# Transformer layer: two attention branches, gated merge, MLP and layer norms

A Trainium2 kernel in raw Bass, and a series of changes to it. Each change is traced through the code, then its result is given.

One layer runs as five hand-written engine programs, of which SP's issues DMAs, ordered against each other by counting semaphores. In the projections and the MLP, each matmul operand is split into a high part (ACT copy) and a low part (DVE subtract, except half of `obl`, which Pool subtracts), and PE forms such a product as high×high, high×low and low×high in PSUM. Weights of the input, branch and up projections stream through two slots (`w_raw`, `w_hi`, `w_lo`), and in `product` slot s accumulates in banks 2s and 2s+1. After the output projection `mix`, DVE adds the residual and normalises eight 128-token tiles, Pool applies the affine part, and PE transposes each tile into the banks named by `H_BANK`. ACT and DVE then split these tiles into `hh` and `hl` for the up projection of the MLP.

## The inputs

The reference program's inputs, by name, type and shape:

~~~text
x: float32 [1, 1024, 1024]
w_in: float32 [1, 1024, 4120]
cmp_pos_k: float32 [1, 32, 64]
cmp_w1_k: float32 [1, 32, 64, 256]
cmp_w2_k: float32 [1, 256, 64]
cmp_pos_v: float32 [1, 32, 64]
cmp_w1_v: float32 [1, 32, 64, 256]
cmp_w2_v: float32 [1, 256, 64]
sink_logits: float32 [1, 8]
w_branch_a: float32 [1, 512, 1024]
w_branch_b: float32 [1, 512, 1024]
w_out: float32 [1, 1024, 1024]
ln1_g: float32 [1, 1024]
ln1_b: float32 [1, 1024]
w_up: float32 [1, 1024, 4096]
w_down: float32 [1, 4096, 1024]
ln2_g: float32 [1, 1024]
ln2_b: float32 [1, 1024]
~~~

## The kernel

This version passes the check below. Parts that the changes do not touch are left out, as marked.

~~~python
from contextlib import ExitStack
import numpy as np
import concourse.bass as bass
from concourse import mybir
F32 = mybir.dt.float32
F32R = mybir.dt.float32r
ALU = mybir.AluOpType
ACT = mybir.ActivationFunctionType
P = 128
SEQ = 1024
D_MODEL = 1024
HEAD_DIM = 64
HEADS = 8
KV = 2
R = HEADS // KV
CMP_LEN = 32
CMP_STRIDE = 16
CMP_HIDDEN = 4 * HEAD_DIM
SWA_WINDOW = 128
NSA_WINDOW = 512
D_FF = 4 * D_MODEL
LN_EPS = 1e-5
MASKED = 2.0 ** 100
ALPHA = 2.0 ** 0.25
QB = SEQ // P
KT = D_MODEL // P
HALF = 512
CB = 64
CT = CMP_LEN * HEAD_DIM // P
BRANCHES = 3
CHUNK = 2
CHUNKS = D_FF // (CHUNK * P)
KVW = KV * HEAD_DIM
COL_QA = 0
COL_KC = HEADS * HEAD_DIM
COL_VC = COL_KC + KVW
COL_KS = COL_VC + KVW
COL_VS = COL_KS + KVW
COL_KW = COL_VS + KVW
COL_VW = COL_KW + KVW
COL_GA = COL_VW + KVW
COL_QB = COL_GA + BRANCHES * HEADS
COL_KB = COL_QB + HEADS * HEAD_DIM
COL_VB = COL_KB + KVW
COL_GATE_A = COL_VB + KVW
COL_GATE_B = COL_GATE_A + D_MODEL
SLOPES = [2.0 ** (-8.0 * (i + 1) / (2 * HEADS)) for i in range(2 * HEADS)]
GATES = 2 * D_MODEL // P
TURNS = {"swa": 1, "nsa": 3}
PT_RING = 4
EAGER = {"sums": 0.14, "stage_high": -0.22}
HANDOVER = 0.15
GELU_IN = (2.0 / np.pi) ** 0.5
def mixer(u):
    return "swa" if u["kind"] == "swa" else "nsa"
def at_least(engine, sem, count):
    if not (isinstance(count, int) and count <= 0):
        engine.wait_ge(sem, count)
# ... lines 59 to 90 left out
        u["segs"] = [s for segs in u["parts"] for s in segs]
        u["first_of_step"] = kind != "wc"
        u["last_of_step"] = kind != "slc"
        step += u["last_of_step"]
        units.append(u)
    return units, step, seg, block
def attention_orders(units, mixer, q_free, score_free, block_free):
    def cost(kind, u, i):
        if kind in ("scores", "maxima", "exp", "scale"):
            keys = [s["keys"] for s in u["parts"][i]]
            return {"scores": sum(2 * max(0.11, n / 2400) for n in keys), "maxima": sum(0.07 + n / 960 for n in keys),
                    "exp": sum(0.31 + n / 1200 for n in keys), "scale": sum(0.25 + n / 1200 for n in keys)}[kind]
        return {"stage_high": 0.85, "stage_low": 0.85, "sinks": 0.1, "sums": 0.08, "turn": 0.43, "high": 0.5,
                "low": 0.62, "weigh": 0.43, "out_low": 0.5, "out": 0.7, "split_high": 1.0, "split_low": 1.15,
                "branch_high": 1.0, "branch_low": 1.15,
                "gate_piece": 1.3, "gate_out": 1.1}[kind]
    engines = {"pe": ("weigh", "turn", "scores", "gate_piece"),
               "act": ("split_high", "gate_out", "out_low", "high", "exp", "stage_high"),
               "dve": ("split_low", "out", "low", "sums", "stage_low", "maxima"),
               "pool": ("scale", "sinks")}
    if mixer == "nsa":
        engines = {"pe": ("turn", "weigh", "scores"),
                   "act": ("out_low", "high", "exp", "stage_high", "branch_high"),
                   "dve": ("out", "low", "sums", "maxima", "stage_low", "branch_low"), "pool": ("scale",)}
    steps = [u for u in units if u["first_of_step"]]
    parts = [(u, i) for u in units for i in range(len(u["parts"]))]
    blocks = [(u, i) for u in units for i in range(len(u["blocks"]))]
    swa = [u for u in units if u["kind"] == "swa"]
    ends_of_step = [u for u in units if u["last_of_step"]]
    work = {"stage_high": [(u, 0) for u in steps], "stage_low": [(u, 0) for u in steps],
            "out_low": [(u, 0) for u in ends_of_step], "out": [(u, 0) for u in ends_of_step], "sinks": [(u, 0) for u in swa],
            **{k: parts for k in ("scores", "maxima", "exp", "sums", "scale")},
            **{k: blocks for k in ("turn", "high", "low", "weigh")}, "gate_piece": [(None, n) for n in range(GATES * KT)],
            "gate_out": [(None, b) for b in range(GATES)],
            "split_high": [(None, b) for b in range(GATES + 2)], "split_low": [(None, b) for b in range(GATES + 2)]}
    turns = TURNS[mixer]
    if mixer == "swa":
        ends = {kind: [0.0] * (2 if kind.startswith("split") else 0) for kind in work}
        work = {kind: [x for x in items if x[0] is None or x[0]["kind"] == "swa"] for kind, items in work.items()}
    else:
        ends = {kind: [0.0] * sum(x[0] is None or x[0]["kind"] == "swa" for x in items) for kind, items in work.items()}
        work.update(branch_high=[(None, 0)], branch_low=[(None, 0)])
        ends.update(branch_high=[], branch_low=[])
# ... lines 134 to 167 left out
def layer(nc, x, w_in, pos_k, w1_k, w2_k, pos_v, w1_v, w2_v, sinks, w_branch_a, w_branch_b, w_out,
# ... lines 169 to 172 left out
    def sb(name, at, shape, dt=F32):
        return nc.alloc_sbuf_tensor_at(name, shape, dt, offset=base + int(at * kb_))
    def sem(name):
        return ctx.enter_context(nc.semaphore(name))
# ... lines 177 to 257 left out
    gates_dram = nc.dram_tensor("gates", [2, KT, P, SEQ], F32, kind="Internal").ap()
# ... lines 259 to 262 left out
    ps = ctx.enter_context(nc.psum_tensor("ps", [P, 8, HALF], F32))
    def wide(bank):
        return ps[:, bank:bank + 2, :].rearrange("p a b -> p (a b)")
    def score_row(part):
        first, banks = score_bank[part]
        return ps[:, first:first + banks, :].rearrange("p a b -> p (a b)")
    def tiles(bank):
        return ps[:, bank:bank + 2, :].rearrange("p a (b c) -> p (a b) c", c=P)
    SCORE_BANKS = {"swa": (4, 5), "nsa": (0, 1, 2, 3)}
    TURN_BANKS = {"swa": (6,), "nsa": (4, 5, 6)}
    OUT_BANK = 7
    HIDDEN_BANK, SMALL_BANK = 6, 7
    POS_BANK = 3
    H_BANK = (4, 6, 2, 4, 6, 4, 6, 4)
    Y_BANK = ((0, 2), (4, 6))
    const_ready = sem("const_ready")
    window_masks_ready = sem("window_masks_ready")
    masks_ready = sem("masks_ready")
    pool_step = sem("pool_step")
    small_in = sem("small_in")
    sinks_in = sem("sinks_in")
    cmp_w_in = sem("cmp_w_in")
    x_in = [sem(f"x_in{i}") for i in range(4)]
    x_turned = [sem(f"x_turned{i}") for i in range(2)]
    xh_ready = [sem(f"xh_ready{i}") for i in range(2)]
# ... lines 288 to 406 left out
    SWA_STEPS = sum(u["kind"] == "swa" for u in units)
    SWA_BLOCKS = sum(len(u["blocks"]) for u in units if u["kind"] == "swa")
    SWA_SEGS = sum(len(u["segs"]) for u in units if u["kind"] == "swa")
    def probs(u):
        return {"swa": p_swa[u["step"] % 2], "slc": p_slc, "wc": p_wc}[u["kind"]]
    def slope(u, s):
        return float(SLOPES[(0 if u["kind"] == "swa" else HEADS) + R * u["g"] + s["r"]])
    def turn_bank(u, t):
        return TURN_BANKS[mixer(u)][t % TURNS[mixer(u)]]
    def query_scale(u, r):
        return float(np.float32(-HEAD_DIM ** -0.5 / slope(u, {"r": r})))
    def table(u, s):
        if s["what"] == "cmp":
            return t_cmp[:, u["qb"], :]
        t = {"slc": t_slc, "win": t_win, "swa": t_swa}[s["what"]]
        return t[:, s["table0"]:s["table0"] + s["keys"]]
    def heads_out(u):
        return qb_ if u["kind"] == "swa" else qa
    W_COLS = ([COL_QB, COL_QB + P, COL_KB, COL_VB, COL_QB + 2 * P, COL_QB + 3 * P]
              + [col + j * P for j in range(KT) for col in (COL_GATE_A, COL_GATE_B)]
              + [COL_KC, COL_VC] + [COL_QA + j * P for j in range(4)] + [COL_KS, COL_VS, COL_KW, COL_VW, COL_GA])
    GATE_USE = 3
    NSA_USE = GATE_USE + KT
    UP_USE = ((len(W_COLS) + 1) // 2, len(W_COLS) // 2)
    def wait_taken(engine, slot, uses):
        if GATE_USE < uses <= NSA_USE:
            engine.wait_ge(gate_copied[slot], uses - GATE_USE)
        elif uses > 0:
            engine.wait_ge(product_taken[slot], uses if uses <= GATE_USE else uses - KT)
    SHIFTED_BY_POOL = QB - 1
    def columns(w, col):
        return w[0, :, bass.ds(col, P)].rearrange("(k p) c -> p k c", p=P)
    block = ctx.enter_context(nc.Block())
    @block.sync
    def _(sp):
        def load_x(n, slot, tile, loaded, used):
            at_least(sp, used[slot], n)
            sp.dma_start(x_raw[slot][:, :], x[0, bass.ds(tile * P, P), :]).then_inc(loaded[slot], 16)
        def load_w(slot, n, src):
            at_least(sp, w_lo_ready[slot], n)
            sp.dma_start(w_raw[slot][:, :, :], src).then_inc(w_loaded[slot], 16)
        def load_row(slot, n, src):
            at_least(sp, row_lo_ready[slot], n)
            sp.dma_start(row_raw[slot][:, :], src).then_inc(row_loaded[slot], 16)
        def load_block(b):
            load_w(b % 2, b // 2, columns(w_in, W_COLS[b]))
# ... lines 453 to 464 left out
        def store_gates(j):
            for side in range(2):
                sp.wait_ge(gate_copied[side], j + 1)
                sp.dma_start(gates_dram[side, j, :, :], gate_raw[side][:, :]).then_inc(gate_stored[side], 16)
# ... lines 469 to 487 left out
        def load_branches(j):
            slot = j % 2
            for side, w in enumerate((w_branch_a, w_branch_b)):
                sp.dma_start(w_raw[slot][:, 4 * side:4 * side + 4, :], columns(w, j * P)).then_inc(wb_loaded[slot], 16)
        def load_gates(j):
            for side in range(2):
                sp.dma_start(sg[j % 2][:, side, :], gates_dram[side, j, :, :]).then_inc(gates_back[j % 2], 16)
        for j in (1, 0):
            sp.wait_ge(w_lo_ready[j], UP_USE[j])
            load_branches(j)
        sp.wait_ge(values_done, BLOCKS)
# ... lines 499 to 536 left out
        for t in range(QB):
            if t < SHIFTED_BY_POOL:
                sp.wait_ge(out_ready, t + 1)
            else:
                sp.wait_ge(late_out_ready, t - SHIFTED_BY_POOL + 1)
            sp.dma_start(out[0, t * P:(t + 1) * P, :], acc[:, t, :]).then_inc(stored, 16)
        sp.wait_ge(stored, 16 * QB)
    @block.gpsimd
    def _(pool):
        pool.memset(ident[:, :], 0.0).then_inc(pool_step, 1)
        pool.wait_ge(pool_step, 1)
        pool.affine_select(out=ident[:, :], in_=ident[:, :], pattern=[[-1, P]], compare_op=ALU.not_equal,
                           fill=1.0, base=0, channel_multiplier=1).then_inc(const_ready, 1)
        pool.memset(eps[:, :], LN_EPS).then_inc(const_ready, 1)
        pool.memset(seen[:, :], 1.0).then_inc(pool_step, 1)
        for kind in range(2):
            pool.memset(cx[kind][:, :, :, CB - 1:CB], 0.0).then_inc(pool_step, 1)
        pool.wait_ge(pool_step, 2)
        pool.affine_select(out=seen[:, :], in_=seen[:, :], pattern=[[0, 1]], compare_op=ALU.is_ge,
                           fill=0.0, base=-(CMP_LEN - 1), channel_multiplier=1).then_inc(const_ready, 1)
        for t, back in ((t_swa, P), (t_win, NSA_WINDOW)):
            pool.iota(t[:, :], [[-1, back + P]], base=back, channel_multiplier=1,
                      allow_small_or_imprecise_dtypes=True).then_inc(window_masks_ready, 1)
        for n, (t, back) in enumerate(((t_swa, P), (t_win, NSA_WINDOW))):
# ... lines 561 to 566 left out
        def place_sinks(u):
            at_least(pool, probs_turned, u["buffer_free"])
            keys = u["parts"][0][0]["keys"]
            pool.tensor_copy(probs(u)[:, :, keys], sink_neg[:, R * u["g"]:R * (u["g"] + 1)]).then_inc(sinks_placed, 1)
        def scale_probs(u, part):
            pool.wait_ge(scale_ready, u["part0"] + part + 1)
            for s in u["parts"][part]:
                row = probs(u)[:, s["r"], s["at"]:s["at"] + s["keys"]]
# ... lines 575 to 589 left out
        for kind in range(2):
            for g in range(KV):
                seq = kcs[2 * kind + g][:, :].rearrange("p (c t two) -> p two t c", t=CT // 2, two=2)
                for late in range(2):
                    rows = slice(late * CT // 2, (late + 1) * CT // 2)
                    pos = posT[:, kind * CT + late * CT // 2:kind * CT + (late + 1) * CT // 2]
                    pool.tensor_tensor(cx[kind][:, rows, g, 0:CB - 1], seq[:, 0, :, late:late + CB - 1],
                                       pos.unsqueeze(2).to_broadcast([P, CT // 2, CB - 1]),
                                       ALU.add).then_inc(cx_ready, 1)
        pool.wait_ge(product_done[0], UP_USE[0])
        pool.iota(t_slc[:, :], [[-1, SEQ + P]], base=SEQ, channel_multiplier=1,
                  allow_small_or_imprecise_dtypes=True).then_inc(masks_ready, 1)
# ... lines 602 to 617 left out
        def norm_affine(t):
            pool.wait_ge(normed, t + 1)
            pool.tensor_tensor(acc[:, t, :], acc[:, t, :], ln_g[:, :], ALU.mult).then_inc(ln_scaled, 1)
            pool.wait_ge(ln_scaled, t + 1)
            pool.tensor_tensor(acc[:, t, :], acc[:, t, :], ln_b[:, :], ALU.add).then_inc(ln_done, 1)
# ... lines 623 to 638 left out
    def _(act):
        def split_x(n, slot, tile):
            act.wait_ge(x_turned[slot], n + 1)
            act.activation(xh[:, :, bass.ds(tile * P, P)], tiles(4 + 2 * slot), ACT.Copy).then_inc(xh_ready[slot], 1)
        def split_w(slot, n):
            act.wait_ge(w_loaded[slot], (n + 1) * 16)
            at_least(act, product_done[slot], n)
            act.activation(w_hi[slot][:, :, :], w_raw[slot][:, :, :], ACT.Copy).then_inc(w_hi_ready[slot], 1)
# ... lines 647 to 650 left out
        def keys_high(what, slot, n):
            act.wait_ge(product_done[slot], n + 1)
            for g in range(KV):
                rows = slice(g * HEAD_DIM, (g + 1) * HEAD_DIM)
# ... lines 655 to 657 left out
        def values_high(what, i):
            act.wait_ge(v_turned, i + 1)
            for g in range(KV):
                act.activation(v_hl[what][:, :, g, 0:HEAD_DIM], tiles(4)[:, :, g * HEAD_DIM:(g + 1) * HEAD_DIM],
                               ACT.Copy).then_inc(v_hi_ready, 1)
        def product_out(dst, slot, n):
            act.wait_ge(product_done[slot], n + 1)
            act.activation(dst, wide(2 * slot), ACT.Copy).then_inc(product_taken[slot], 1)
        split_w(0, 1)
        product_out(qb_[:, 0, :], 0, 0)
# ... lines 668 to 703 left out
        def outputs_low(u):
            act.wait_ge(values_done, u["block0"] + len(u["blocks"]))
            at_least(act, o_ready, 2 * u["step"])
            act.activation(o_sum[mixer(u)][0:HEAD_DIM, :, :],
                           ps[HEAD_DIM:P, OUT_BANK, :].rearrange("p (r q) -> p r q", r=R),
                           ACT.Copy).then_inc(o_low_ready, 1)
        def branch_high(slot, i):
            act.wait_ge(wb_loaded[slot], i * 32 + 32)
            at_least(act, y_done[0], i * 2 + (slot - 1) if not isinstance(i, int) or i else 0)
            act.activation(w_hi[slot][:, :, :], w_raw[slot][:, :, :], ACT.Copy).then_inc(wb_hi_ready[slot], 1)
        def gate_out(b):
            side, j = b % 2, b // 2
            act.wait_ge(product_done[side], GATE_USE + j + 1)
            at_least(act, gate_stored[side], 16 * j)
            act.activation(gate_raw[side][:, :], wide(2 * side), ACT.Copy).then_inc(gate_copied[side], 1)
        def attention(m):
            for n, (what, u, i) in enumerate(orders[m]["act"]):
# ... lines 721 to 739 left out
        act.wait_ge(o_ready, 2 * SWA_STEPS)
        act.wait_ge(product_done[0], NSA_USE + 1)
        for g in range(KV):
            rows = slice(g * HEAD_DIM, (g + 1) * HEAD_DIM)
            act.activation(kcs[g][0:HEAD_DIM, :], wide(0)[rows, :], ACT.Copy).then_inc(kc_ready, 1)
            act.activation(kcs[g][HEAD_DIM:P, 0:SEQ - 1], wide(0)[rows, 1:SEQ],
                           ACT.Copy).then_inc(kc_ready if g == 0 else product_taken[0], 1)
        split_w(1, NSA_USE + 1)
        for i in range(2):
# ... lines 749 to 751 left out
        act.wait_ge(hidden_done, 1)
        act.activation(g_in[:, :], ps[:, HIDDEN_BANK, :], ACT.Copy).then_inc(hidden_copied, 1)
        act.wait_ge(gelu_step, 3)
        act.activation(g_u[:, :], g_t[:, :], ACT.Tanh, scale=float(GELU_IN)).then_inc(tanh_done, 1)
# ... lines 756 to 770 left out
        product_out(vT[:, :], 1, NSA_USE + 4)
        act.wait_ge(product_done[1], UP_USE[1])
        branch_high(1, 0)
        product_out(gaT[:, :], 0, NSA_USE + 5)
        values_high("win", 2)
        act.wait_ge(product_done[0], UP_USE[0])
        attention("nsa")
        def merge(i, more):
# ... lines 779 to 794 left out
        def stage_merged(slot, n, tile):
            at_least(act, mix_done[slot], n)
            act.activation(mst_hi[slot][:, :, :], merged[:, :, bass.ds(tile * P, P)],
                           ACT.Copy).then_inc(mst_hi_ready[slot], 1)
        def deviation(slot, count):
            act.wait_ge(var_ready, count + 1)
            act.activation(rstd[:, slot, 0:1], mv[:, slot, 1:2], ACT.Sqrt, bias=eps[:, :]).then_inc(std_ready, 1)
# ... lines 802 to 806 left out
        act.wait_ge(merged_ready, KT)
        for slot in range(2):
            act.activation(mst_hi[slot][:, KT - 1, :], merged[:, KT - 1, slot * P:(slot + 1) * P],
                           ACT.Copy).then_inc(mst_hi_ready[slot], 1)
        act.wait_ge(y_done[0], KT)
        split_w(0, UP_USE[0])
        split_w(1, UP_USE[1])
        with act.Fori(0, QB // 2 - 1) as i:
            for slot in range(2):
                deviation(slot, i * 2 + slot)
                stage_merged(slot, i + 1, (i + 1) * 2 + slot)
        def split_h(t):
            act.wait_ge(h_turned, t + 1)
            act.activation(hh[:, :, t * P:(t + 1) * P], tiles(H_BANK[t]), ACT.Copy).then_inc(hh_ready, 1)
        deviation(0, QB - 2)
        act.wait_ge(mix_done[1], QB // 2)
        split_h(0)
        split_h(1)
        deviation(1, QB - 1)
        for t in range(2, QB):
            split_h(t)
        def relu_out(slot, c):
            act.wait_ge(product_done[slot], c + (UP_USE[slot] + 1))
            at_least(act, usq_ready[slot], c)
            act.activation(relu[slot][:, :], wide(2 * slot), ACT.Relu).then_inc(relu_ready[slot], 1)
        def hidden_high(slot, c, parity):
            act.wait_ge(usq_ready[slot], c + 1)
            at_least(act, down_done, (c - 1) * 16)
            act.activation(uh[parity][:, slot, :], usq[slot][:, :], ACT.Copy).then_inc(uh_ready[slot], 1)
        def down_weights(c):
            for slot in range(CHUNK):
                act.wait_ge(row_loaded[slot], (c + 1) * 16)
                at_least(act, down_done, c * 16)
                act.activation(wd_hi[slot][:, :], row_raw[slot][:, :], ACT.Copy).then_inc(row_hi_ready[slot], 1)
# ... lines 841 to 860 left out
        for slot in range(CHUNK):
            act.wait_ge(row_loaded[slot], CHUNKS * 16)
            act.wait_ge(product_done[slot], UP_USE[slot] + CHUNKS)
            act.activation(wd_last_hi[slot][:, :], row_raw[slot][:, :], ACT.Copy).then_inc(row_hi_ready[slot], 1)
        def deviation2(t):
# ... lines 866 to 871 left out
        def normalise2(t):
            act.wait_ge(shift_ready, t + 1)
            act.activation(acc[:, t, :], acc[:, t, :], ACT.Identity, scale=rstd2[:, t, 1:2],
                           bias=rstd2[:, t, 2:3]).then_inc(normed2, 1)
# ... lines 876 to 881 left out
    def _(dve):
        def split_x(n, slot, tile):
            dve.wait_ge(xh_ready[slot], n + 1)
            cols = bass.ds(tile * P, P)
            dve.tensor_tensor(xl[:, :, cols], tiles(4 + 2 * slot), xh[:, :, cols],
                              ALU.subtract).then_inc(xl_ready[slot], 1)
        def split_w(slot, n):
            dve.wait_ge(w_hi_ready[slot], n + 1)
            dve.tensor_tensor(w_lo[slot][:, :, :], w_raw[slot][:, :, :], w_hi[slot][:, :, :],
                              ALU.subtract).then_inc(w_lo_ready[slot], 1)
# ... lines 892 to 895 left out
        dve.wait_ge(pos_turned, 1)
        dve.tensor_copy(posT[:, :], ps[:, POS_BANK, 0:2 * CT]).then_inc(pos_ready, 1)
        def keys_low(what, slot, number):
            dve.wait_ge(kv_hi_ready, 4 * number + 4)
            for g in range(KV):
                rows = slice(g * HEAD_DIM, (g + 1) * HEAD_DIM)
                for to in range(2):
                    last = dve.tensor_tensor(k_lo[what][to * HEAD_DIM:(to + 1) * HEAD_DIM, g, :], wide(2 * slot)[rows, :],
                                             k_hi[what][rows, g, :], ALU.subtract)
                    last.then_inc(product_taken[slot] if g and to else kv_lo_ready, 1)
        def values_low(what, number):
            dve.wait_ge(v_hi_ready, 2 * number + 2)
            for g in range(KV):
                dve.tensor_tensor(v_hl[what][:, :, g, HEAD_DIM:P], tiles(4)[:, :, g * HEAD_DIM:(g + 1) * HEAD_DIM],
                                  v_hl[what][:, :, g, 0:HEAD_DIM], ALU.subtract).then_inc(v_lo_ready, 1)
        def product_out(dst, slot, n):
            dve.wait_ge(product_done[slot], n + 1)
            dve.tensor_copy(dst, wide(2 * slot)).then_inc(product_taken[slot], 1)
        split_w(0, 1)
        dve.wait_ge(sinks_in, 16)
# ... lines 916 to 926 left out
        def stage_queries(u):
            step = u["step"]
            for r in range(R):
# ... lines 930 to 932 left out
                dve.scalar_tensor_tensor(
# ... lines 934 to 936 left out
                    op0=ALU.mult, op1=ALU.subtract).then_inc(q_lo_ready, 1)
        def maxima(u, part):
            p = probs(u)
            at_least(dve, probs_turned, u["buffer_free"])
            dve.wait_ge(scores_done, u["part0"] + part + 1)
            row = score_row(u["part0"] + part)
            for s in u["parts"][part]:
# ... lines 944 to 949 left out
        def one_over_sums(u, part):
            n, segs = u["number"] % 2, u["parts"][part]
            dve.wait_ge(exp_done, segs[-1]["number"] + 1)
            cols = slice(segs[0]["column"], segs[-1]["column"] + 1)
            dve.reciprocal(row_s[mixer(u)][:, n, cols], row_l[mixer(u)][:, n, cols]).then_inc(scale_ready, 1)
        def turned_low(u, i):
            t = u["block0"] + i
            rows = CB if u["blocks"][i][0] == "cmp" else P
            dve.wait_ge(pt_hi_ready, t + 1)
            dve.tensor_tensor(pt_lo[mixer(u)][t % PT_RING][0:rows, :, :], ps[0:rows, turn_bank(u, t), :].rearrange("p (r q) -> p r q", r=R),
                              pt_hi[mixer(u)][t % PT_RING][0:rows, :, :], ALU.subtract).then_inc(pt_lo_ready, 1)
# ... lines 961 to 968 left out
        def branch_low(slot, i):
            dve.wait_ge(wb_hi_ready[slot], i + 1)
            dve.tensor_tensor(w_lo[slot][:, :, :], w_raw[slot][:, :, :], w_hi[slot][:, :, :],
                              ALU.subtract).then_inc(wb_lo_ready[slot], 1)
# ... lines 973 to 996 left out
        split_w(0, NSA_USE + 1)
        dve.wait_ge(product_done[1], NSA_USE + 1)
        for g in range(KV):
            rows = slice(g * HEAD_DIM, (g + 1) * HEAD_DIM)
            dve.tensor_copy(kcs[KV + g][0:HEAD_DIM, :], wide(2)[rows, :]).then_inc(vc_ready, 1)
            dve.tensor_copy(kcs[KV + g][HEAD_DIM:P, 0:SEQ - 1],
                            wide(2)[rows, 1:SEQ]).then_inc(vc_ready if g == 0 else product_taken[1], 1)
        split_w(1, NSA_USE + 1)
        for i in range(2):
# ... lines 1006 to 1024 left out
        dve.tensor_tensor(v_hl["cmp"][0:CB, 0, :, HEAD_DIM:P],
                          ps[0:CB, SMALL_BANK, P:2 * P].rearrange("p (g d) -> p g d", g=KV),
                          v_hl["cmp"][0:CB, 0, :, 0:HEAD_DIM], ALU.subtract).then_inc(cmp_lo_ready, 1)
        split_w(1, NSA_USE + 4)
        keys_low("win", 0, 2)
# ... lines 1030 to 1037 left out
        def merged_heads_low():
            for slot in range(2):
                dve.wait_ge(mst_head_hi, slot + 1)
                dve.tensor_tensor(mst_lo[slot][:, 0:KT - 1, :], merged[:, 0:KT - 1, slot * P:(slot + 1) * P],
                                  mst_hi[slot][:, 0:KT - 1, :], ALU.subtract).then_inc(mst_head_lo, 1)
# ... lines 1043 to 1056 left out
        for half in range(2):
            dve.wait_ge(oa_hi_ready, half + 1)
            rows = slice(2 * half, 2 * half + 2)
            dve.tensor_tensor(oal[:, rows, :], qa[:, rows, :], oah[:, rows, :], ALU.subtract).then_inc(oa_lo_ready, 1)
# ... lines 1061 to 1063 left out
        merge(KT // 2 - 1, False)
        def split_row(slot, n, lo, hi):
            dve.wait_ge(row_hi_ready[slot], n + 1)
            dve.tensor_tensor(lo, row_raw[slot][:, :], hi, ALU.subtract).then_inc(row_lo_ready[slot], 1)
        def stage_merged(slot, n, tile):
            dve.wait_ge(mst_hi_ready[slot], n + 1)
            dve.tensor_tensor(mst_lo[slot][:, :, :], merged[:, :, bass.ds(tile * P, P)], mst_hi[slot][:, :, :],
                              ALU.subtract).then_inc(mst_lo_ready[slot], 1)
        STEPS_OF_NORM = 3
        def norm(t, slot, count):
            for half in range(2):
                dve.bn_stats(bn[:, slot, half, :], acc[:, t, half * HALF:(half + 1) * HALF]).then_inc(ln_step, 1)
            dve.wait_ge(ln_step, count * STEPS_OF_NORM + 2)
            dve.bn_aggr(mv[:, slot, :], bn[:, slot, :, :].rearrange("p a b -> p (a b)")).then_inc(var_ready, 1)
            dve.wait_ge(std_ready, count + 1)
            dve.reciprocal(rstd[:, slot, 1:2], rstd[:, slot, 0:1]).then_inc(ln_step, 1)
            dve.wait_ge(ln_step, count * STEPS_OF_NORM + 3)
            dve.tensor_scalar(acc[:, t, :], acc[:, t, :], mv[:, slot, 0:1], rstd[:, slot, 1:2],
                              ALU.subtract, ALU.mult).then_inc(normed, 1)
        def add_residual(slot, n, t):
            dve.wait_ge(xres_in[slot], (n + 1) * 16)
            dve.wait_ge(mix_done[slot], n + 1)
            dve.scalar_tensor_tensor(out=acc[:, t, :], in0=x_raw[slot][:, :], scalar=ALPHA, in1=wide(2 * slot),
                                     op0=ALU.mult, op1=ALU.add).then_inc(z_ready[slot], 1)
            dve.wait_ge(z_ready[slot], n + 1)
        dve.wait_ge(gated[1], KT)
        dve.tensor_tensor(merged[:, KT - 1, :], sg[1][:, 0, :], sg[1][:, 1, :], ALU.add).then_inc(merged_ready, 1)
        for slot in range(2):
            dve.wait_ge(mst_hi_ready[slot], 1)
            dve.tensor_tensor(mst_lo[slot][:, KT - 1, :], merged[:, KT - 1, slot * P:(slot + 1) * P],
                              mst_hi[slot][:, KT - 1, :], ALU.subtract).then_inc(mst_lo_ready[slot], 1)
        split_w(0, UP_USE[0])
        split_w(1, UP_USE[1])
        for i in range(QB // 2 - 1):
            for slot in range(2):
                add_residual(slot, i, i * 2 + slot)
                norm(i * 2 + slot, slot, i * 2 + slot)
                stage_merged(slot, i + 1, (i + 1) * 2 + slot)
        def split_h(t):
            dve.wait_ge(hh_ready, t + 1)
            dve.tensor_tensor(hl[:, :, t * P:(t + 1) * P], tiles(H_BANK[t]), hh[:, :, t * P:(t + 1) * P],
                              ALU.subtract).then_inc(hl_ready, 1)
        add_residual(0, QB // 2 - 1, QB - 2)
        norm(QB - 2, 0, QB - 2)
        add_residual(1, QB // 2 - 1, QB - 1)
        split_h(0)
        split_h(1)
        norm(QB - 1, 1, QB - 1)
        for t in range(2, QB):
            split_h(t)
        def hidden_low(slot, c, parity):
            dve.wait_ge(uh_ready[slot], c + 1)
            dve.tensor_tensor(ul[parity][:, slot, :], usq[slot][:, :], uh[parity][:, slot, :],
                              ALU.subtract).then_inc(ul_ready[slot], 1)
        def add_down(c, q):
            dve.wait_ge(down_done, c * 16 + (q + 1))
            cols = acc[:, q // 2, (q % 2) * HALF:(q % 2 + 1) * HALF]
            dve.tensor_tensor(cols, cols, ps[:, 4 + q % 4, :], ALU.add).then_inc(down_added, 1)
        def mlp_step(c, parity, ups, splits):
            for slot in range(CHUNK):
# ... lines 1124 to 1153 left out
        def minus_mean(t):
            dve.wait_ge(down_added, 16 * (CHUNKS - 1) + 2 * t + 2)
            dve.tensor_scalar(mv2[:, t, 0:1], sums2[:, t, 0:1], sums2[:, t, 1:2], -1.0 / D_MODEL,
                              ALU.add, ALU.mult).then_inc(mean2_ready, 1)
        def scale_and_shift(t):
            dve.wait_ge(std2_ready, t + 1)
            dve.reciprocal(rstd2[:, t, 1:2], rstd2[:, t, 0:1]).then_inc(rstd2_step, 1)
            dve.wait_ge(rstd2_step, t + 1)
            dve.tensor_scalar(rstd2[:, t, 2:3], mv2[:, t, 0:1], rstd2[:, t, 1:2], 1.0,
                              ALU.mult, ALU.mult).then_inc(shift_ready, 1)
        def scale_rows(t):
            dve.wait_ge(normed2, t + 1)
            dve.tensor_tensor(acc[:, t, :], acc[:, t, :], ln_g[:, :], ALU.mult).then_inc(scaled2, 1)
        def shift_rows(t):
            dve.wait_ge(scaled2, t + 1)
            dve.tensor_tensor(acc[:, t, :], acc[:, t, :], ln_b[:, :], ALU.add).then_inc(late_out_ready, 1)
# ... lines 1170 to 1183 left out
    def _(pe):
        def turn_x(t):
            pe.wait_ge(x_in[t % 4], 16 * (t // 4 + 1))
            at_least(pe, xl_ready[t % 2], t // 2)
            for k in range(KT):
                last = pe.transpose(tiles(4 + 2 * (t % 2))[:, k, :], x_first[t % 4][:, k * P:(k + 1) * P], ident[:, :])
            last.then_inc(x_turned[t % 2], 1)
        def product_piece(slot, n, k, hi, lo, taken):
            if k == 0:
                pe.wait_ge(w_lo_ready[slot], n + 1)
# ... lines 1194 to 1196 left out
                for half in range(2):
                    last = pe.matmul(ps[:, 2 * slot + half, :], w[slot][:, k, :],
                                     a[:, k, half * HALF:(half + 1) * HALF],
                                     start=(k == 0 and p == 0), stop=(k == KT - 1 and p == 2))
            if k == KT - 1:
                last.then_inc(product_done[slot], 1)
        def part_product(slot, tokens, tiles_of_k, hi, lo):
            for k in tiles_of_k:
                for p, (w, a) in enumerate(((w_hi, hi), (w_hi, lo), (w_lo, hi))):
                    last = pe.matmul(wide(2 * slot)[:, tokens], w[slot][:, k, :], a[:, k, tokens],
                                     start=(k == 0 and p == 0), stop=(k == KT - 1 and p == 2))
            return last
        def product(slot, n, hi, lo, taken):
            for k in range(KT):
                product_piece(slot, n, k, hi, lo, taken)
        def project(slot, n):
            product(slot, n, xh, xl, n)
# ... lines 1214 to 1216 left out
        pe.wait_ge(small_in, 32)
        pe.transpose(ps[:, POS_BANK, 0:2 * CT], pos_nat[:, :], ident[0:2 * CT, 0:2 * CT]).then_inc(pos_turned, 1)
        for slot in range(2):
            pe.wait_ge(xl_ready[slot], 2)
        for slot in range(2):
            pe.wait_ge(w_lo_ready[slot], 1)
            for part in range(2):
                turn_x(4 + 2 * slot + part)
                part_product(slot, slice(0, HALF), range(part * KT // 2, (part + 1) * KT // 2), xh, xl)
        for slot in range(2):
            pe.wait_ge(xl_ready[slot], QB // 2)
        pe.wait_ge(pos_ready, 1)
        for slot in range(2):
            part_product(slot, slice(HALF, SEQ), range(KT), xh, xl).then_inc(product_done[slot], 1)
        project(0, 1)
        project(1, 1)
        project(0, 2)
        def turn_values(src, number, slot, n):
            wait_taken(pe, slot, n + 1)
            at_least(pe, v_lo_ready, 2 * number)
            for k in range(QB):
                last = pe.transpose(tiles(4)[:, k, :], src[:, k * P:(k + 1) * P], ident[:, :])
            last.then_inc(v_turned, 1)
        turn_values(vT, 0, 1, 1)
        project(1, 2)
        def in_banks(start, count):
            edges = [start] + [e for e in (HALF, 2 * HALF) if start < e < start + count] + [start + count]
            return [(a - start, b - a) for a, b in zip(edges, edges[1:])]
        def scores(u, part):
            number = u["part0"] + part
            row = score_row(number)
            pe.wait_ge(q_lo_ready, R * (u["step"] + 1))
            at_least(pe, row_max, scores_free[number][1])
            for s in u["parts"][part]:
                for c, n in in_banks(s["score0"], s["keys"]):
                    for k in (k_hi, k_lo):
                        last = pe.matmul(row[:, s["score0"] + c:s["score0"] + c + n],
                                         q_st[mixer(u)][u["step"] % 2][:, s["r"], :],
                                         k[s["what"]][:, u["g"], s["key0"] + c:s["key0"] + c + n],
                                         start=(k is k_hi), stop=(k is k_lo))
            last.then_inc(scores_done, 1)
        def turn_probs(u, i):
            t = u["block0"] + i
# ... lines 1260 to 1266 left out
            for r in range(R):
                last = pe.transpose(ps[0:rows, turn_bank(u, t), r * P:(r + 1) * P], probs(u)[:, r, at:at + rows],
                                    ident[:, :])
            last.then_inc(probs_turned, 1)
        def weigh_values(u, i):
            t = u["block0"] + i
# ... lines 1273 to 1279 left out
            for n, pt in enumerate((pt_hi, pt_lo)):
                last = pe.matmul(ps[:, OUT_BANK, :], v_hl[what][0:rows, kb, u["g"], :],
                                 pt[mixer(u)][t % PT_RING][0:rows, :, :].rearrange("p r q -> p (r q)"),
                                 start=(first and n == 0), stop=(last_block and n == 1))
            last.then_inc(values_done, 1)
        def attention(m):
            for what, u, i in orders[m]["pe"]:
# ... lines 1287 to 1300 left out
            for slot in range(2):
                project(slot, NSA_USE + i)
        pe.wait_ge(o_ready, 2 * SWA_STEPS)
        pe.wait_ge(row_max, SWA_SEGS)
        pe.wait_ge(pt_lo_ready, SWA_BLOCKS)
        pe.wait_ge(cx_ready, 8)
        pe.wait_ge(pool_step, 4)
        pe.wait_ge(cmp_w_in, 80)
        for kind in range(2):
            for f in range(2):
                col = (2 * kind + f) * P
                for t in range(CT):
                    last = pe.matmul(ps[:, HIDDEN_BANK, col:col + P], cw1[kind][:, t, f * P:(f + 1) * P],
                                     cx[kind][:, t, :, :].rearrange("p g c -> p (g c)"),
                                     start=(t == 0), stop=(t == CT - 1))
        last.then_inc(hidden_done, 1)
        project(0, NSA_USE + 3)
        pe.wait_ge(gelu_ready, 1)
# ... lines 1319 to 1321 left out
        for g in range(KV):
            for f in range(2):
                last = pe.matmul(ps[0:CB, SMALL_BANK, P + g * HEAD_DIM:P + (g + 1) * HEAD_DIM],
                                 g_out[:, 1, f, g, :], cw2v[:, f, :], start=(f == 0), stop=(f == 1))
        last.then_inc(cmp_done, 1)
        project(1, NSA_USE + 3)
        project(0, NSA_USE + 4)
# ... lines 1329 to 1335 left out
        for slot in range(2):
            wait_taken(pe, slot, UP_USE[slot])
        attention("nsa")
        pe.wait_ge(o_ready, 2 * STEPS)
# ... lines 1340 to 1343 left out
        def merge(i):
            for slot in range(2):
                pe.wait_ge(wb_lo_ready[slot], i + 1)
                at_least(pe, gated[slot], i * 2)
                for side, hi, lo in ((1, obh, obl), (0, oah, oal)):
                    if side == 0 and slot == 0:
                        pe.wait_ge(oa_lo_ready, 2)
                    for k in range(4):
                        for p, (w, a) in enumerate(((w_hi, hi), (w_hi, lo), (w_lo, hi))):
                            for half in range(2):
                                last = pe.matmul(ps[:, Y_BANK[slot][side] + half, :], w[slot][:, 4 * side + k, :],
                                                 a[:, k, half * HALF:(half + 1) * HALF],
                                                 start=(k == 0 and p == 0), stop=(k == 3 and p == 2))
                    last.then_inc(y_done[side], 1)
        merge(0)
        with pe.Fori(1, KT // 2) as i:
            merge(i)
        def mix(n, slot, head_first=False):
            if head_first:
                pe.wait_ge(mst_head_lo, slot + 1)
            else:
                pe.wait_ge(mst_lo_ready[slot], n + 1)
            at_least(pe, z_ready[slot], n)
            for k in range(KT):
                if head_first and k == KT - 1:
                    pe.wait_ge(mst_lo_ready[slot], 1)
                for p, (a, w) in enumerate(((mst_hi, wo_hi), (mst_hi, wo_lo), (mst_lo, wo_hi))):
                    for half in range(2):
                        last = pe.matmul(ps[:, 2 * slot + half, :], a[slot][:, k, :],
                                         w[:, k, half * HALF:(half + 1) * HALF],
                                         start=(k == 0 and p == 0), stop=(k == KT - 1 and p == 2))
            last.then_inc(mix_done[slot], 1)
        pe.wait_ge(gated[0], KT)
        pe.wait_ge(wo_lo_ready, KT)
        mix(0, 0, True)
        mix(0, 1, True)
        with pe.Fori(1, QB // 2) as i:
            for slot in range(2):
                mix(i, slot)
        def turn_h(t):
            pe.wait_ge(ln_done, t + 1)
            before = [b for b in range(t) if H_BANK[b] == H_BANK[t]]
            if before:
                pe.wait_ge(hl_ready, before[-1] + 1)
            elif t == 2:
                pe.wait_ge(z_ready[1], QB // 2)
            for k in range(KT):
                last = pe.transpose(tiles(H_BANK[t])[:, k, :], acc[:, t, k * P:(k + 1) * P], ident[:, :])
            last.then_inc(h_turned, 1)
        for t in range(QB - 3):
            turn_h(t)
        def up(c):
            for slot in range(CHUNK):
                at_least(pe, relu_ready[slot], c)
                product(slot, c + UP_USE[slot], hh, hl, 0)
        def down(c, parity, wd_hi=wd_hi, wd_lo=wd_lo):
            for slot in range(CHUNK):
                pe.wait_ge(row_lo_ready[slot], c + 1)
                pe.wait_ge(ul_ready[slot], c + 2)
            for q in range(16):
                if q >= 4:
                    pe.wait_ge(down_added, c * 16 + (q - 3))
                else:
                    at_least(pe, down_added, c * 16 + (q - 3) if not isinstance(c, int) or c else 0)
                tile, half = q // 2, q % 2
                for f in range(CHUNK):
                    for p, (a, w) in enumerate(((uh, wd_hi), (uh, wd_lo), (ul, wd_hi))):
                        last = pe.matmul(ps[:, 4 + q % 4, :], a[parity][:, f, tile * P:(tile + 1) * P],
                                         w[f][:, half * HALF:(half + 1) * HALF],
                                         start=(f == 0 and p == 0), stop=(f == CHUNK - 1 and p == 2))
                last.then_inc(down_done, 1)
        for slot in range(2):
            pe.wait_ge(w_lo_ready[slot], UP_USE[slot] + 1)
        pe.wait_ge(z_ready[0], QB // 2)
        for turned, quarter, slot in ((2, 0, 0), (4, 1, 0), (4, 0, 1), (4, 1, 1), (6, 2, 0), (6, 2, 1), (8, 3, 0), (8, 3, 1)):
            pe.wait_ge(hl_ready, turned)
            last = part_product(slot, slice(quarter * 2 * P, (quarter + 1) * 2 * P), range(KT), hh, hl)
            if quarter == 3:
                last.then_inc(product_done[slot], 1)
            t = {(0, 0): QB - 3, (1, 0): QB - 2, (0, 1): QB - 1}.get((quarter, slot))
            if t:
                turn_h(t)
        up(1)
        down(0, 0)
        up(2)
        down(1, 1)
        with pe.Fori(1, CHUNKS // 2 - 1) as i:
            up(i * 2 + 1)
# ... lines 1432 to 1438 left out
_INS = ["x", "w_in", "cmp_pos_k", "cmp_w1_k", "cmp_w2_k", "cmp_pos_v", "cmp_w1_v", "cmp_w2_v", "sink_logits",
        "w_branch_a", "w_branch_b", "w_out", "ln1_g", "ln1_b", "w_up", "w_down", "ln2_g", "ln2_b"]
def kernel(**inputs):
# ... lines 1442 to 1445 left out
    args = [nc.dram_tensor(name, a.shape, mybir.dt.from_np(a.dtype), kind="ExternalInput").ap()
            for name, a in arrays.items()]
    args.append(nc.dram_tensor("out_h", (1, SEQ, D_MODEL), F32, kind="ExternalOutput").ap())
# ... lines 1449 to 1451 left out
~~~

## The check

Each version is built for the chip and then run in the instruction-level simulator with its race detector on. The run must end, and the outputs must be finite and agree with the reference within bounds. A version can fail by a data race (a PSUM bank conflict among them), a semaphore race, a deadlock, NaN or inf, wrong values, a read of memory that it has not written, or a refusal by the build. The simulator fills memory that was never written with NaN and refuses most reads of bytes that still belong to an earlier tile.

## Change 1, to the kernel above

This one passes the check and is taken as given; some later changes start from it.

~~~diff
--- before.py
+++ after.py
@@ -810,21 +810,17 @@
                            ACT.Copy).then_inc(mst_hi_ready[slot], 1)
         act.wait_ge(y_done[0], KT)
         split_w(0, UP_USE[0])
-        split_w(1, UP_USE[1])
         with act.Fori(0, QB // 2 - 1) as i:
             for slot in range(2):
                 deviation(slot, i * 2 + slot)
                 stage_merged(slot, i + 1, (i + 1) * 2 + slot)
-        def split_h(t):
+        for slot in range(2):
+            deviation(slot, QB - 2 + slot)
+        split_w(1, UP_USE[1])
+        act.wait_ge(mix_done[1], QB // 2)
+        for t in range(QB):
             act.wait_ge(h_turned, t + 1)
             act.activation(hh[:, :, t * P:(t + 1) * P], tiles(H_BANK[t]), ACT.Copy).then_inc(hh_ready, 1)
-        deviation(0, QB - 2)
-        act.wait_ge(mix_done[1], QB // 2)
-        split_h(0)
-        split_h(1)
-        deviation(1, QB - 1)
-        for t in range(2, QB):
-            split_h(t)
         def relu_out(slot, c):
             act.wait_ge(product_done[slot], c + (UP_USE[slot] + 1))
             at_least(act, usq_ready[slot], c)
@@ -1093,24 +1089,19 @@
             dve.tensor_tensor(mst_lo[slot][:, KT - 1, :], merged[:, KT - 1, slot * P:(slot + 1) * P],
                               mst_hi[slot][:, KT - 1, :], ALU.subtract).then_inc(mst_lo_ready[slot], 1)
         split_w(0, UP_USE[0])
-        split_w(1, UP_USE[1])
         for i in range(QB // 2 - 1):
             for slot in range(2):
                 add_residual(slot, i, i * 2 + slot)
                 norm(i * 2 + slot, slot, i * 2 + slot)
                 stage_merged(slot, i + 1, (i + 1) * 2 + slot)
-        def split_h(t):
+        for slot in range(2):
+            add_residual(slot, QB // 2 - 1, QB - 2 + slot)
+            norm(QB - 2 + slot, slot, QB - 2 + slot)
+        split_w(1, UP_USE[1])
+        for t in range(QB):
             dve.wait_ge(hh_ready, t + 1)
             dve.tensor_tensor(hl[:, :, t * P:(t + 1) * P], tiles(H_BANK[t]), hh[:, :, t * P:(t + 1) * P],
                               ALU.subtract).then_inc(hl_ready, 1)
-        add_residual(0, QB // 2 - 1, QB - 2)
-        norm(QB - 2, 0, QB - 2)
-        add_residual(1, QB // 2 - 1, QB - 1)
-        split_h(0)
-        split_h(1)
-        norm(QB - 1, 1, QB - 1)
-        for t in range(2, QB):
-            split_h(t)
         def hidden_low(slot, c, parity):
             dve.wait_ge(uh_ready[slot], c + 1)
             dve.tensor_tensor(ul[parity][:, slot, :], usq[slot][:, :], uh[parity][:, slot, :],
@@ -1414,7 +1405,6 @@
                 last.then_inc(down_done, 1)
         for slot in range(2):
             pe.wait_ge(w_lo_ready[slot], UP_USE[slot] + 1)
-        pe.wait_ge(z_ready[0], QB // 2)
         for turned, quarter, slot in ((2, 0, 0), (4, 1, 0), (4, 0, 1), (4, 1, 1), (6, 2, 0), (6, 2, 1), (8, 3, 0), (8, 3, 1)):
             pe.wait_ge(hl_ready, turned)
             last = part_product(slot, slice(quarter * 2 * P, (quarter + 1) * 2 * P), range(KT), hh, hl)
~~~

## Change 2, on top of change 1

~~~diff
--- before.py
+++ after.py
@@ -273,7 +273,7 @@
     OUT_BANK = 7
     HIDDEN_BANK, SMALL_BANK = 6, 7
     POS_BANK = 3
-    H_BANK = (4, 6, 2, 4, 6, 4, 6, 4)
+    H_BANK = (4, 6, 0, 2, 4, 6, 4, 6)
     Y_BANK = ((0, 2), (4, 6))
     const_ready = sem("const_ready")
     window_masks_ready = sem("window_masks_ready")
@@ -1191,10 +1191,10 @@
                                      start=(k == 0 and p == 0), stop=(k == KT - 1 and p == 2))
             if k == KT - 1:
                 last.then_inc(product_done[slot], 1)
-        def part_product(slot, tokens, tiles_of_k, hi, lo):
+        def half_product(slot, half, tiles_of_k, hi, lo):
             for k in tiles_of_k:
                 for p, (w, a) in enumerate(((w_hi, hi), (w_hi, lo), (w_lo, hi))):
-                    last = pe.matmul(wide(2 * slot)[:, tokens], w[slot][:, k, :], a[:, k, tokens],
+                    last = pe.matmul(ps[:, 2 * slot + half, :], w[slot][:, k, :], a[:, k, half * HALF:(half + 1) * HALF],
                                      start=(k == 0 and p == 0), stop=(k == KT - 1 and p == 2))
             return last
         def product(slot, n, hi, lo, taken):
@@ -1213,12 +1213,12 @@
             pe.wait_ge(w_lo_ready[slot], 1)
             for part in range(2):
                 turn_x(4 + 2 * slot + part)
-                part_product(slot, slice(0, HALF), range(part * KT // 2, (part + 1) * KT // 2), xh, xl)
+                half_product(slot, 0, range(part * KT // 2, (part + 1) * KT // 2), xh, xl)
         for slot in range(2):
             pe.wait_ge(xl_ready[slot], QB // 2)
         pe.wait_ge(pos_ready, 1)
         for slot in range(2):
-            part_product(slot, slice(HALF, SEQ), range(KT), xh, xl).then_inc(product_done[slot], 1)
+            half_product(slot, 1, range(KT), xh, xl).then_inc(product_done[slot], 1)
         project(0, 1)
         project(1, 1)
         project(0, 2)
@@ -1381,7 +1381,7 @@
             for k in range(KT):
                 last = pe.transpose(tiles(H_BANK[t])[:, k, :], acc[:, t, k * P:(k + 1) * P], ident[:, :])
             last.then_inc(h_turned, 1)
-        for t in range(QB - 3):
+        for t in range(QB - 2):
             turn_h(t)
         def up(c):
             for slot in range(CHUNK):
@@ -1403,16 +1403,14 @@
                                          w[f][:, half * HALF:(half + 1) * HALF],
                                          start=(f == 0 and p == 0), stop=(f == CHUNK - 1 and p == 2))
                 last.then_inc(down_done, 1)
+        pe.wait_ge(hl_ready, QB // 2)
         for slot in range(2):
             pe.wait_ge(w_lo_ready[slot], UP_USE[slot] + 1)
-        for turned, quarter, slot in ((2, 0, 0), (4, 1, 0), (4, 0, 1), (4, 1, 1), (6, 2, 0), (6, 2, 1), (8, 3, 0), (8, 3, 1)):
-            pe.wait_ge(hl_ready, turned)
-            last = part_product(slot, slice(quarter * 2 * P, (quarter + 1) * 2 * P), range(KT), hh, hl)
-            if quarter == 3:
-                last.then_inc(product_done[slot], 1)
-            t = {(0, 0): QB - 3, (1, 0): QB - 2, (0, 1): QB - 1}.get((quarter, slot))
-            if t:
-                turn_h(t)
+            half_product(slot, 0, range(KT), hh, hl)
+            turn_h(QB - 2 + slot)
+        pe.wait_ge(hl_ready, QB)
+        for slot in range(2):
+            half_product(slot, 1, range(KT), hh, hl).then_inc(product_done[slot], 1)
         up(1)
         down(0, 0)
         up(2)
~~~

The change reassigns `H_BANK`, turns six tiles up front instead of five, and replaces quarter products with `half_product` calls on whole banks. Two things are to be checked: whether the `z_ready[1]` wait in `turn_h(2)` also protects `add_residual`'s reads of the banks that tiles 2 and 3 overwrite, and whether `hl_ready` at `QB // 2` frees every bank the first `half_product` calls write.

With the new `H_BANK`, tile 2 lands in banks 0 and 1 and tile 3 in banks 2 and 3, which are the `wide(0)` and `wide(2)` that `add_residual` reads. DVE runs the last slot 0 call first and then waits for `z_ready[0]` to reach 4 itself; only after that does the last slot 1 call raise `z_ready[1]` to 4. The wait in `turn_h(2)` for `z_ready[1]` at 4 therefore covers both bank pairs, and `turn_h(3)` comes later in the same PE program.

DVE raises `hl_ready` once per tile in order, each time after `hh_ready` reached `t + 1`. At 4, both the ACT copies and the DVE subtracts of tiles 0 to 3 are finished, so banks 0 to 3 are free and columns 0 to 511 of `hh` and `hl` are filled. `turn_h(6)` needs `hl_ready` at 5 and `turn_h(7)` at 6; tiles 4 and 5 were turned up front, so both can be met. `hl_ready` at 8 precedes the second halves, and each slot still gets one `product_done` increment. For the input projection, `2 * slot + half` names the same bank that the old slices addressed.

Verdict: it passes the check.

Result: the version passed the check.

## Change 3, on top of change 2

~~~diff
--- before.py
+++ after.py
@@ -1373,11 +1373,10 @@
                 mix(i, slot)
         def turn_h(t):
             pe.wait_ge(ln_done, t + 1)
-            before = [b for b in range(t) if H_BANK[b] == H_BANK[t]]
-            if before:
-                pe.wait_ge(hl_ready, before[-1] + 1)
-            elif t == 2:
-                pe.wait_ge(z_ready[1], QB // 2)
+            if t >= 4:
+                pe.wait_ge(hl_ready, t - 3 if t < 6 else t - 1)
+            elif t >= 2:
+                pe.wait_ge(z_ready[t - 2], QB // 2)
             for k in range(KT):
                 last = pe.transpose(tiles(H_BANK[t])[:, k, :], acc[:, t, k * P:(k + 1) * P], ident[:, :])
             last.then_inc(h_turned, 1)
~~~

The change replaces the search over `H_BANK` in `turn_h` with explicit wait counts on `hl_ready` and on `z_ready[t - 2]`. Two things are to be checked: whether the counts `t - 3` and `t - 1` cover the split of the tile that last held the same banks, and whether `z_ready[t - 2]` at `QB // 2` covers the last `add_residual` read of the banks of tiles 2 and 3.

`H_BANK` is `(4, 6, 0, 2, 4, 6, 4, 6)` here, so the tiles before 4, 5, 6 and 7 in the same banks are 0, 1, 4 and 5. DVE raises `hl_ready` once per tile in order, so the split of tile b is complete at b + 1. The needed counts are 1, 2, 5 and 6. `t - 3` gives 1 and 2 for t = 4 and 5, and `t - 1` gives 5 and 6 for t = 6 and 7. Each such DVE subtract waited for ACT's `hh_ready`, so the ACT reads of these banks are covered as well.

Tiles 2 and 3 take banks 0 to 1 and 2 to 3. `add_residual` reads `wide(2 * slot)`, which is banks 0 to 1 for slot 0 and banks 2 to 3 for slot 1, and increments `z_ready[slot]` on that very instruction. Each slot has three calls in the loop and one after it, four in all, so `z_ready[t - 2]` at 4 follows the last read of exactly the banks that tile t overwrites.

While `turn_h(2)` writes banks 0 and 1, DVE may still read banks 2 and 3, which are different banks. Tiles 0 and 1 had no bank wait before and have none now.

Verdict: it passes the check.

Result: the version passed the check.

## Change 4, on top of change 1

~~~diff
--- before.py
+++ after.py
@@ -273,7 +273,7 @@
     OUT_BANK = 7
     HIDDEN_BANK, SMALL_BANK = 6, 7
     POS_BANK = 3
-    H_BANK = (4, 6, 2, 4, 6, 4, 6, 4)
+    H_BANK = (4, 6, 0, 2, 4, 6, 4, 6)
     Y_BANK = ((0, 2), (4, 6))
     const_ready = sem("const_ready")
     window_masks_ready = sem("window_masks_ready")
@@ -1381,7 +1381,7 @@
             for k in range(KT):
                 last = pe.transpose(tiles(H_BANK[t])[:, k, :], acc[:, t, k * P:(k + 1) * P], ident[:, :])
             last.then_inc(h_turned, 1)
-        for t in range(QB - 3):
+        for t in range(QB - 2):
             turn_h(t)
         def up(c):
             for slot in range(CHUNK):
@@ -1410,9 +1410,8 @@
             last = part_product(slot, slice(quarter * 2 * P, (quarter + 1) * 2 * P), range(KT), hh, hl)
             if quarter == 3:
                 last.then_inc(product_done[slot], 1)
-            t = {(0, 0): QB - 3, (1, 0): QB - 2, (0, 1): QB - 1}.get((quarter, slot))
-            if t:
-                turn_h(t)
+            if (quarter, slot) in ((1, 0), (1, 1)):
+                turn_h(QB - 2 + slot)
         up(1)
         down(0, 0)
         up(2)
~~~

The change reassigns `H_BANK`, turns six tiles before the quarter products, and turns the last two after the quarter-1 products of each slot. Two things are to be checked: whether the `hl_ready` wait before each `part_product` covers the split of any tile still held in that slot's banks, and whether the `hl_ready` waits in `turn_h(6)` and `turn_h(7)` can be met at their new places.

`H_BANK[2]` is now 0, so `turn_h(2)` transposes tile 2 into banks 0 and 1. All six early turns run before the quarter products. Of their waits, the highest on the splits is in `turn_h(5)`, for `hl_ready` at 2. The first tuple, `(2, 0, 0)`, again waits only for `hl_ready` at 2, which covers the splits of tiles 0 and 1. Then `part_product(0, slice(0, 256), ...)` writes columns 0 to 255 of `wide(0)`, which lie in bank 0.

ACT's copy of tile 2 waits for `h_turned` at 3 and reads `tiles(0)`, which is banks 0 and 1. `hl_ready` at 3 would show PE that this copy had finished, but no PE wait on `hl_ready` reaches 3 before the product, and PE does not wait on `hh_ready` here. The PE write and the ACT read meet in one bank with nothing between them. The PSUM page of the Trainium skill says that the hardware does not arbitrate this, and the product can also destroy tile 2's values before they are split.

The later places hold. `hl_ready` at 4 precedes slot 1's first write to bank 2, and `turn_h(6)` and `turn_h(7)` need 5 and 6, for tiles already turned.

Verdict: it fails with a data race.

Result: the version failed with a data race.

~~~text
PsumBankConflict: PSUM bank conflict (core 0): PE WRITE(ps) and the earlier Activation READ(ps) both use PSUM bank 0, partitions 0-31, and nothing orders them: the earlier instruction is Activation instruction #736 and engine PE is only synchronized with Activation instructions through #735. Two engines may not access one 2048-byte PSUM bank within the same 32-partition quadrant at the same time, reads included and whether or not their bytes overlap (here partitions 0-127 on Activation and 0-127 on PE): the bank is one single-ported RAM per partition and the hardware does not arbitrate. On trn2 the NEFF runs to completion and NRT reports TRAINIUM_NC_ERROR_TYPE_PSUM_COLLISION (NRT_EXEC_COMPLETED_WITH_ERR, code 1004), a colliding read can return corrupted data and a colliding Activation or DVE write is mostly dropped; measured for every pairing of a PE write, an Activation read or write and a DVE read or write in one block, clean across quadrants and across banks. Order the two with a semaphore wait, or put them on different banks. (neuron-cc's scheduler fences such pairs, in a pass concourse does not run; Tile serializes the accesses to each PSUM bank.)
[cut]
~~~
